# A change to a kernel

A Trainium2 kernel in raw Bass. Each change is traced through the code before it is run; then its result is given, and at the end why.

## The inputs

From the reference program:

~~~python
D_MODEL = 1024
BATCH = 1
SEQ = 256
DEPTH = 1
HEAD_DIM = 64
N_Q_HEADS = D_MODEL // HEAD_DIM
N_KV_HEADS = N_Q_HEADS // 4
Q_PER_KV = N_Q_HEADS // N_KV_HEADS
ATTN_WIDTH = N_Q_HEADS * HEAD_DIM
KV_WIDTH = N_KV_HEADS * HEAD_DIM
WINDOW = 128
ATTN_BLOCK = 128
ROPE_THETA = 10000.0
CONV_WIDTH = D_MODEL
CONV_KERNEL = 3
N_BRANCH = 2
IN_WIDTH = ATTN_WIDTH + 2 * KV_WIDTH + 3 * CONV_WIDTH + N_BRANCH * D_MODEL
N_EXPERTS = 32
TOP_K = 4
D_FF = D_MODEL
SWIGLU_LIMIT = 7.0
SWIGLU_ALPHA = 1.702
MOE_BLOCK = 128
RMS_EPS = 1e-5
kernel_name = "hybrid_swa_shortconv_moe_block"
_drawn_inputs = setup_inputs
def setup_inputs(seed: int = 0) -> dict:
    key = jax.random.key(seed)
    ks = jax.random.split(key, 20)
    f32 = jnp.float32
    nrm = lambda k, shape, s: jax.random.normal(k, shape, f32) * s
    L = DEPTH
    return {
        "x": nrm(ks[0], (BATCH, SEQ, D_MODEL), 1.0),
        "g_mix": 1.0 + nrm(ks[1], (L, D_MODEL), 0.02),
        "w_in": nrm(ks[2], (L, D_MODEL, IN_WIDTH), D_MODEL ** -0.5),
        "b_in": nrm(ks[3], (L, IN_WIDTH), 0.02),
        "sinks": nrm(ks[4], (L, N_Q_HEADS), 0.5),
        "w_conv": nrm(ks[5], (L, CONV_KERNEL, CONV_WIDTH), CONV_KERNEL ** -0.5),
        "w_attn_o": nrm(ks[6], (L, ATTN_WIDTH, D_MODEL), ATTN_WIDTH ** -0.5),
        "w_conv_o": nrm(ks[7], (L, CONV_WIDTH, D_MODEL), CONV_WIDTH ** -0.5),
        "w_out": nrm(ks[8], (L, D_MODEL, D_MODEL), D_MODEL ** -0.5),
        "g_ffn": 1.0 + nrm(ks[9], (L, D_MODEL), 0.02),
        "w_router": nrm(ks[10], (L, D_MODEL, N_EXPERTS), D_MODEL ** -0.5),
        "b_router": nrm(ks[11], (L, N_EXPERTS), 0.01),
        "w_gate": nrm(ks[12], (L, N_EXPERTS, D_MODEL, D_FF), D_MODEL ** -0.5),
        "b_gate": nrm(ks[13], (L, N_EXPERTS, D_FF), 0.02),
        "w_up": nrm(ks[14], (L, N_EXPERTS, D_MODEL, D_FF), D_MODEL ** -0.5),
        "b_up": nrm(ks[15], (L, N_EXPERTS, D_FF), 0.02),
        "w_down": nrm(ks[16], (L, N_EXPERTS, D_FF, D_MODEL), D_FF ** -0.5),
        "b_down": nrm(ks[17], (L, N_EXPERTS, D_MODEL), 0.02),
        "g_final": 1.0 + nrm(ks[18], (D_MODEL,), 0.02),
    }
def setup_inputs(seed=0):
    import zlib
    import numpy as np
    out = dict(_drawn_inputs(seed))
    spreads = {}
    factors = {'sinks': 4.911, 'b_gate': 6.776, 'b_up': 8.0, 'b_down': 6.53, 'g_final': 2.902}
    for name, (base, spread) in spreads.items():
        noise = np.random.default_rng([zlib.crc32(name.encode()), seed]).standard_normal(out[name].shape)
        drawn = base * np.exp(spread * noise) if base else spread * noise
        out[name] = __import__('jax').numpy.asarray(drawn.astype(out[name].dtype))
    for name, factor in factors.items():
        out[name] = (out[name] * factor).astype(out[name].dtype)
    return out
~~~

## The kernel

This version passes the check below. Parts that the changes do not touch are left out, as marked.

~~~python
from contextlib import ExitStack
import concourse.bass as bass
import numpy as np
from concourse import mybir
F32 = mybir.dt.float32
F32R = mybir.dt.float32r
BF16 = mybir.dt.bfloat16
I32 = mybir.dt.int32
U32 = mybir.dt.uint32
ALU = mybir.AluOpType
ACT = mybir.ActivationFunctionType
AX = mybir.AxisListType
P = 128
D = 1024
KB = D // P
T = 256
TT = T // P
HD = 64
NQ = D // HD
NKV = NQ // 4
NE = 32
TOPK = 4
EPS = 1e-5
LIMIT, ALPHA = 7.0, 1.702
CW = 64
CAP = 64
NJ = T * TOPK // CAP - 1
NK = T // CAP - 1
NEVER = 999.0
MASKED = -3.0e38
PW = 256
NIN = 6 * NKV + 2
NP1 = NIN + 12
RING1 = 3
RUN = 4
RUNS = KB // RUN
RING = 32 // RUN
AREAS = RUN // 2
PHYS = [2, 3, 4, 5, 1, 0, 6, 7]
EP = 3 * RUNS
UNROLL = 4
assert EP * UNROLL % RING == 0 and NE % UNROLL == 0
C_ID, C_TRI, C_ONE, C_M0, C_M1 = 0, 128, 256, 384, 512
C_IOTA = 768
C_COS, C_SIN = 832, 1088
C_COL = 1344
C_UP = 1346
C_SEL = 1410
C_W = 1442
# ... lines 50 to 70 left out
    def __init__(self, eng, sem):
        self.eng, self.sem, self.n, self.base = eng, sem, 0, 0
    def link(self, ins):
        ins.then_inc(self.sem, 1)
        self.n += 1
        self.eng.wait_ge(self.sem, self.base + self.n)
    def begin_loop(self, i, per_turn):
        self.at, self.per_turn, self.before = self.n, per_turn, self.base
        self.base = self.before + i * per_turn
    def end_loop(self, turns):
        assert self.n - self.at == self.per_turn, (self.n - self.at, self.per_turn)
        self.base = self.before
        self.n = self.at + self.per_turn * turns
def hybrid_block(nc, A, out):
    ctx = ExitStack()
    with ctx:
        def sb(name, shape, dt=F32):
            return ctx.enter_context(nc.sbuf_tensor(name, shape, dt))
        def sem(name):
            return ctx.enter_context(nc.semaphore(name))
# ... lines 91 to 96 left out
        ph1_at = -(-nc.sbuf_base // 32) * 32
        h2b = sb("h2b", [P, 3, TT, D], BF16)
# ... lines 99 to 101 left out
        wr = sb("wr", [P, KB, NE])
        bias3 = sb("bias3", [3 * NE, 2, D], BF16)
        pick = sb("pick", [3 * NE, NE], BF16)
        chosen = sb("chosen", [3 * NE, CW], BF16)
        work = sb("work", [P, 5120])
# ... lines 107 to 112 left out
        G = sb("G", [P, TT, CW], BF16)
# ... lines 114 to 120 left out
        psum = ctx.enter_context(nc.psum_tensor("psum", [P, 8, 512], F32))
        def slot(s):
            return ring[:, s // AREAS, (s % AREAS) * KB * PW:(s % AREAS + 1) * KB * PW]
        def parts(name, at, shape):
            return nc.alloc_sbuf_tensor_at(name, shape, F32R, offset=at)
        def at_slot(s):
            return ring_at + s * KB * PW * 4
# ... lines 128 to 132 left out
        mH, mL = parts("mH", mt_at, [P, KB, T]), parts("mL", normed_at, [P, KB, T])
# ... lines 134 to 137 left out
        ph1 = nc.alloc_sbuf_tensor_at("ph1", [P, 3072], F32, offset=ph1_at)
        kT = ph1[:, 0:512].rearrange("p (b t) -> p b t", b=2)
        V = ph1[:, 512:1024].rearrange("p (a c) -> p a c", a=TT)
# ... lines 141 to 149 left out
        xT = work[:, 0:2048].rearrange("p (k t) -> p k t", k=KB)
        squares = [work[:, at:at + PW] for at in (2048, 2304, 3584, 3840, 4096, 4352, 4608, 4864)]
        Gw = work[:, 0:256].rearrange("p (t h c) -> p t h c", t=TT, h=2)
        S = work[:, 256:512]
        xe = work[:, 512:1024].rearrange("p (k c) -> p k c", k=KB)
        gm = work[:, 1024:1536]
        sg = work[:, 1536:2048]
        uc = work[:, 2048:2560]
        act = work[:, 2560:3072]
        act_runs = act.rearrange("p (h i r) -> p h i r", i=P, r=RUN)
        aT = work[:, 3072:3584].rearrange("p (k c) -> p k c", k=KB)
        bdn = normed[0:NE, 0, :]
        bias = work[0:3 * NE, 0:2048].rearrange("p (m n) -> p m n", m=2)
        ysb = work[:, 3584:4096]
        onehot = work[:, 4096:4352].rearrange("p (t k e) -> p t k e", t=TT, k=TOPK)
        lg = work[:, 4352:4416].rearrange("p (t e) -> p t e", t=TT)
        top8 = work[:, 4416:4432].rearrange("p (t k) -> p t k", t=TT)
        topf = work[:, 4432:4448].rearrange("p (t k) -> p t k", t=TT)
        topw = work[:, 4448:4456].rearrange("p (t k) -> p t k", t=TT)
# ... lines 169 to 185 left out
        g1T, bT, wcT, g2T = parT[:, 0:8], parT[:, 8:60], parT[:, 60:84], parT[:, 84:92]
        piece_full = [sem(f"piece_full{s}") for s in range(RING1)]
        slot_full = [sem(f"slot_full{s}") for s in range(RING)]
        weights_used = sem("weights_used")
        x_in, par_in, cst_in, small_in = sem("x_in"), sem("par_in"), sem("cst_in"), sem("small_in")
        picked, pick_ready = sem("picked"), sem("pick_ready")
        bias_in, bias_cut, bias_rest = sem("bias_in"), sem("bias_cut"), sem("bias_rest")
        dve_step, act_step, pool_step = sem("dve_step"), sem("act_step"), sem("pool_step")
        ssq_ready, ms_ready, rstd_ready, normed_ready = (sem("ssq_ready"), sem("ms_ready"), sem("rstd_ready"),
                                                         sem("normed_ready"))
        par_turned, par_ready, x_turned, hT_ready = sem("par_turned"), sem("par_ready"), sem("x_turned"), sem("hT_ready")
        blocks_done = sem("blocks_done")
        wH_ready = sem("wH_ready")
# ... lines 199 to 201 left out
        raw_ready, kz_ready = sem("raw_ready"), sem("kz_ready")
# ... lines 203 to 208 left out
        pT_turned, pT_ready, o_ready = sem("pT_turned"), sem("pT_ready"), sem("o_ready")
        branch_read, merged_ready, x1_ready = sem("branch_read"), sem("merged_ready"), sem("x1_ready")
        x1_turned, xT_ready, logits_ready = sem("x1_turned"), sem("xT_ready"), sem("logits_ready")
        xg_ready, high_ready, rest_ready, mid_ready, low_ready = (sem("xg_ready"), sem("high_ready"), sem("rest_ready"),
                                                                  sem("mid_ready"), sem("low_ready"))
# ... lines 214 to 225 left out
        def pieces(w):
            return w.rearrange("(k p) n -> p k n", p=P)
# ... lines 228 to 230 left out
        KCOL, VCOL = D // PW, D // PW + 1
        first = (D + 512) // PW
        CB, CC, CX, GA, GC = (first + 4 * n for n in range(5))
        body_cols = [0, CC, CX, CB, GA, GC]
        def phys(r):
            return PHYS[r]
        block = ctx.enter_context(nc.Block())
        @block.sync
        def _(sp):
            def load1(s, src):
                sp.dma_start(slot(s).rearrange("p (k n) -> p k n", k=KB), src).then_inc(piece_full[s], 16)
            sp.dma_start(xres[:, :, :], A["x"][0].rearrange("(t p) d -> p t d", p=P)).then_inc(x_in, 16)
            load1(0, w_in[:, :, KCOL * PW:(KCOL + 1) * PW])
            load1(1, w_in[:, :, VCOL * PW:(VCOL + 1) * PW])
            load1(2, w_in[:, :, 0:PW])
            def slot_split(n):
                sp.wait_ge(wL0_ready, n + (1 - RING1))
                sp.wait_ge(wL1_ready, n + (1 - RING1))
            ahead = [(0, 1), (0, 2), (0, 3), (0, 4), (0, 5), (1, 0)]
            with sp.Fori(0, NKV - 1) as i:
                for at, (later, c) in enumerate(ahead):
                    slot_split(i * 6 + (3 + at))
                    load1((3 + at) % RING1, w_in[:, :, bass.ds(i * PW + (body_cols[c] + later) * PW, PW)])
            n = NIN - 5
            tail = [w_in[:, :, (body_cols[c] + NKV - 1) * PW:(body_cols[c] + NKV) * PW] for c in range(1, 6)]
            tail += [w[:, :, i * PW:(i + 1) * PW] for i in range(NKV) for w in (w_co, w_ao)]
            tail += [w_o[:, :, i * PW:(i + 1) * PW] for i in range(NKV)]
            for nth, src in enumerate(tail):
                if nth == 7:
                    sp.wait_ge(o_ready, NKV)
                    for m, name in enumerate(("b_up", "b_gate")):
                        for part in range(3):
                            sp.dma_start(bias[part * NE:(part + 1) * NE, m, :], A[name][0]).then_inc(bias_in, 16)
                slot_split(n)
                load1(n % RING1, src)
                n += 1
            def load_expert(e, c, wait):
                for r in range(EP):
                    s = phys((c * EP + r) % RING)
                    wait(r, s)
                    src = experts[r // RUNS][bass.ds(e, 1), :, r % RUNS, :, :]
                    sp.dma_start(ring[:, s, :], src.rearrange("a p r n -> p (a r n)")).then_inc(slot_full[s], 16)
            def expert_turn(it, first):
                for c in range(UNROLL):
                    def wait(r, s):
                        p = c * EP + r
                        if not (first and p < RING):
                            sp.wait_ge(weights_used, it * (UNROLL * EP) + (p + 1 - RING))
                        else:
                            for area in range(s * AREAS, (s + 1) * AREAS):
                                if area < RING1:
                                    slot_split(max(n for n in range(NP1) if n % RING1 == area) + RING1)
                                elif area < 12:
                                    sp.wait_ge(blocks_done, 2 * (NIN + 2 * NKV))
                                    sp.wait_ge(merged_ready, NKV)
                                else:
                                    sp.wait_ge(blocks_done, 2 * NP1)
                    load_expert(it * UNROLL + c, c, wait)
            expert_turn(0, True)
# ... lines 290 to 293 left out
            with sp.If(nov > 0):
                sp.wait_ge(ov_dve, 3)
                with sp.Fori(0, nov) as j:
                    sp.wait_ge(scattered, j + (NE + 1))
                    e = sp.value_load(eid[0:1, bass.ds(j, 1)], min_val=0, max_val=NE - 1)
                    load_expert(e, 0, lambda r, s: None)
            sp.wait_ge(out_ready, 2)
            sp.dma_start(out[0].rearrange("(t p) d -> p t d", p=P), normed[:, :, :]).then_inc(out_done, 16)
            sp.wait_ge(out_done, 16)
        @block.tensor
        def _(pe):
            def bank(b, lo=0, n=512):
                return psum[:, b, lo:lo + n]
            def project_T(b, n, par, src):
                high, low = src
                for m in range(2):
                    pe.wait_ge((wL0_ready, wL1_ready)[m], n + 1)
                    for k in range(KB):
                        for w, x in ((wH, low), (wH, high), (wL, high)):
                            mm = pe.matmul(bank(b, m * T, T), w[:, par, m, k, :], x[:, k, :],
                                           start=(k == 0 and x is low), stop=(k == KB - 1 and w is wL))
                    mm.then_inc(blocks_done, 1)
            def project(b, n, par, src):
                high, low = src
                pe.wait_ge(wL0_ready, n + 1)
                pe.wait_ge(wL1_ready, n + 1)
                for t in range(TT):
                    for k in range(KB):
                        for x, w in ((low, wH), (high, wH), (high, wL)):
                            mm = pe.matmul(bank(b, t * PW, PW).rearrange("p (m n) -> p m n", m=2),
                                           x[:, k, t * P:(t + 1) * P], w[:, par, :, k, :],
                                           start=(k == 0 and x is low), stop=(k == KB - 1 and w is wL))
                mm.then_inc(blocks_done, 2)
            def turn_normed(done):
                for k in range(KB):
                    for t in range(TT):
                        tr = pe.transpose(bank(3 + k // 2, (k % 2) * T + t * P, P), normed[:, t, k * P:(k + 1) * P], ident)
                    if k % 2:
                        tr.then_inc(done, 1)
# ... lines 333 to 392 left out
            def turn_x1(i):
                pe.wait_ge(x1_ready, i + 1)
                if i == 3:
                    pe.wait_ge(xT_ready, 1)
                for k in range(2):
                    for t in range(TT):
                        at = i * PW + k * P
                        tr = pe.transpose(bank(3 + i % 3, k * T + t * P, P), xres[:, t, at:at + P], ident)
                tr.then_inc(x1_turned, 1)
            def route(i):
                pe.wait_ge(xT_ready, i + 1)
                for k in range(2 * i, 2 * i + 2):
                    for t in range(TT):
                        mm = pe.matmul(bank(7 - t, 0, NE), xT[:, k, t * P:(t + 1) * P], wr[:, k, :],
                                       start=(k == 0), stop=(k == KB - 1))
                if i == NKV - 1:
                    mm.then_inc(logits_ready, 1)
            pe.wait_ge(merged_ready, NKV)
            for i in range(NKV):
                if i == 3:
                    pe.wait_ge(x1_ready, 1)
                project(n % 3, n, n % 2, (mH, mL))
                n += 1
                if i >= 2:
                    route(i - 2)
                if i >= 1:
                    turn_x1(i - 1)
            route(2)
            turn_x1(3)
            route(3)
            pe.wait_ge(M_ready, 1)
            one16, tr16 = tri16[:, P:2 * P], tri16[:, 0:P]
            pe.matmul(bank(7, 64, NE), tr16, Mb[:, 0, :], start=True, stop=True)
            pe.matmul(bank(7, 96, NE), one16, Mb[:, 0, :], start=True, stop=False)
            pe.matmul(bank(7, 96, NE), tr16, Mb[:, 1, :], start=False, stop=True)
            pe.matmul(bank(7, 128, NE), one16, Mb[:, 0, :], start=True, stop=False)
            pe.matmul(bank(7, 128, NE), one16, Mb[:, 1, :], start=False, stop=True).then_inc(ranks_ready, 1)
            def gather(nth):
                pe.wait_ge(G_ready, nth + 1)
                for k in range(KB):
                    for t in range(TT):
                        for part in range(3):
                            mm = pe.matmul(bank(6, k * CW, CW), h2b[:, part, t, k * P:(k + 1) * P], G[:, t, :],
                                           start=(t == 0 and part == 0), stop=(t == TT - 1 and part == 2))
                mm.then_inc(gathered, 1)
            def spread_r(nth, b=7):
                pe.wait_ge(Gr_ready, nth + 1)
                for t in range(TT):
                    mm = pe.matmul(bank(b, 256, CW), ones, Gr[:, t, :], start=(t == 0), stop=(t == TT - 1))
                mm.then_inc(slot_r_done, 1)
            def wide(b, src, c, first_r, uses, bias_of):
                if bias_of is not None:
                    for h in range(2):
                        pe.matmul(psum[64 * h:64 * h + 64, b, :], chosen[:, :], bias3[:, bias_of, h * 512:(h + 1) * 512],
                                  start=True, stop=False, tile_position=(0, 64 * h))
                for r in range(first_r, first_r + RUNS):
                    s = phys((c * EP + r) % RING)
                    pe.wait_ge(slot_full[s], uses(c * EP + r))
                    w = ring[:, s, :].rearrange("p (k n) -> p k n", k=RUN)
                    for k2 in range(RUN):
                        k = RUN * (r % RUNS) + k2
                        for h in range(2):
                            mm = pe.matmul(psum[64 * h:64 * h + 64, b, :], src[:, k, :], w[:, k2, h * 512:(h + 1) * 512],
                                           start=(bias_of is None and k == 0), stop=(k == KB - 1),
                                           tile_position=(0, 64 * h))
                    mm.then_inc(weights_used, 1)
            def scatter(nth, chunk):
                pe.wait_ge(ysb_ready, chunk)
                pe.wait_ge(S_ready, chunk)
                for t in range(TT):
                    for h in range(2):
                        mm = pe.matmul(bank(2 * t + h), S[64 * h:64 * h + 64, t * P:(t + 1) * P],
                                       ysb[64 * h:64 * h + 64, :], start=False, stop=False, skip_group_check=True,
                                       tile_position=(64 * h, 0))
                mm.then_inc(scattered, 1)
            def turn_weights(j):
                pe.wait_ge(Gw_ready, j + 1)
                for t in range(TT):
                    tr = pe.transpose(bank(4, t * P, P), Gw[:, t, :, :].rearrange("p h c -> p (h c)"), ident)
                tr.then_inc(S_turned, 1)
            def turn_act(j):
                pe.wait_ge(act_ready, j + 1)
                for b in range(4):
                    tr = pe.transpose(bank(5, b * P, P), act_runs[:, b // RUN, :, b % RUN], ident)
                tr.then_inc(act_turned, 1)
# ... lines 478 to 490 left out
            def expert(j, c, uses):
                pe.wait_ge(xe_ready, j + 1)
                pe.wait_ge(picked, j + 1)
                if j is not first_expert:
                    pe.wait_ge(S_ready, j)
                wide(4, xe, c, 0, uses, 0)
                wide(5, xe, c, RUNS, uses, 1)
                if j is first_expert:
                    spread_down_bias()
                else:
                    scatter(j, j)
                gather(j + 1)
                spread_r(j + 1)
                turn_act(j)
                turn_weights(j)
                pe.wait_ge(aT_ready, j + 1)
                wide(7, aT, c, 2 * RUNS, uses, None)
            pe.wait_ge(low_ready, NKV)
            gather(0)
            pe.wait_ge(bias_rest, 2)
            spread_r(0, 5)
            first_expert = 0
            for c in range(UNROLL):
                expert(c, c, lambda p: 16 * (p // RING + 1))
            first_expert = None
            with pe.Fori(1, NE // UNROLL) as it:
                def uses(p):
                    return it * (16 * UNROLL * EP // RING) + 16 * (p // RING + 1)
# ... lines 519 to 542 left out
                    def uses(p):
                        return j * 16 + 16 * (NE * EP // RING + 1)
# ... lines 545 to 556 left out
        def _(act_e):
# ... lines 558 to 567 left out
            def square_sums(col):
                for t in range(TT):
                    nc.scalar.activation(normed[:, t, :], xres[:, t, :], ACT.Square,
                                         accum_out=small[:, col + t:col + t + 1]).then_inc(ssq_ready, 1)
            def split_high(n, s, uses, par, fresh=False):
                act_e.wait_ge(piece_full[s], uses)
                for m in range(2):
                    if not fresh:
                        act_e.wait_ge(blocks_done, n * 2 + (m - 3))
                    nc.scalar.copy(wH[:, par, m, :, :],
                                   slot(s).rearrange("p (k n) -> p k n", k=KB)[:, :, m * P:(m + 1) * P],
                                   ).then_inc(wH_ready, 1)
            def split_high_in_turn(i, c):
                split_high(i * 6 + (2 + c), (2 + c) % RING1, i * 32 + 16 * ((2 + c) // RING1 + 1), c % 2)
# ... lines 582 to 602 left out
            with act_e.Fori(0, NKV) as i:
# ... lines 604 to 628 left out
                act_e.wait_ge(z_ready, i + 1)
                nc.scalar.copy(zH[:, bass.ds(i * 2, 2), :], ycv).then_inc(zH_ready, 1)
                for which, b, col, due in ((ga, 0, GA, 7), (gc, 1, GC, 8)):
                    act_e.wait_ge(blocks_done, i * 12 + 2 * due)
# ... lines 633 to 637 left out
                    if which is ga:
                        split_high_in_turn(i, 6)
                        act_e.wait_ge(pT_turned, i + 1)
                        nc.scalar.copy(pT[:, 0:4, :].rearrange("p n q -> p (n q)"), psum[:, 3, :]).then_inc(pT_ready, 1)
                        nc.scalar.copy(pT[:, 4:12, :].rearrange("p n q -> p (n q)"),
                                       psum[:, 4:6, :].rearrange("p b n -> p (b n)")).then_inc(pT_ready, 1)
                act_e.wait_ge(o_ready, i + 1)
                nc.scalar.copy(aH[:, bass.ds(i * 2, 2), :].rearrange("p m t -> p (m t)"),
                               psum[:, 6, :]).then_inc(aH_ready, 1)
                act_e.wait_ge(u_ready, i + 1)
            for n in range(NIN, NIN + 2 * NKV):
                if n == NIN + 2:
                    act_e.wait_ge(bias_in, 16 * 6)
                    nc.scalar.copy(bias3[:, :, :], bias).then_inc(bias_cut, 1)
                if n == NIN + 6:
                    act_e.wait_ge(bias_rest, 1)
                    nc.scalar.copy(bias3[0:2 * NE, :, :], bias[0:2 * NE]).then_inc(bias_cut, 1)
                if n + 1 < NP1:
                    split_high(n + 1, (n + 1) % RING1, 16 * ((n + 1) // RING1 + 1), (n + 1) % 2)
                i, second = (n - NIN) // 2, (n - NIN) % 2
                if second and i < NKV:
                    act_e.wait_ge(msum_ready, i + 1)
                    nc.scalar.copy(mH[:, 2 * i:2 * i + 2, :], raw).then_inc(mH_ready, 1)
            def cut_high(i):
                act_e.wait_ge(xg_ready, i + 1)
                at = slice(32 * i, 32 * i + 32)
                nc.scalar.copy(h2k[:, 0, :, at], xg[:, i % 2].rearrange("p t k i -> p (t k) i")).then_inc(high_ready, 1)
            def cut_mid(i):
                act_e.wait_ge(rest_ready, i + 1)
                at = slice(32 * i, 32 * i + 32)
                nc.scalar.copy(h2k[:, 1, :, at], xg[:, i % 2].rearrange("p t k i -> p (t k) i")).then_inc(mid_ready, 1)
            def copy_r(nth, b=7):
                act_e.wait_ge(slot_r_done, nth + 1)
                nc.scalar.copy(slot_r, psum[:, b, 256:256 + CW]).then_inc(slot_r_ready, 1)
            for i in range(NKV):
                if i < NKV - 1:
                    n = NIN + 2 * NKV + i
                    split_high(n + 1, (n + 1) % RING1, 16 * ((n + 1) // RING1 + 1), (n + 1) % 2)
                act_e.wait_ge(x1_ready, i + 1)
                for t in range(TT):
                    nc.scalar.activation(squares[TT * i + t], xres[:, t, i * PW:(i + 1) * PW], ACT.Square,
                                         accum_out=small[:, 12 + 4 * t + i:13 + 4 * t + i]).then_inc(ssq_ready, 1)
                cut_high(i)
                if i < NKV - 1:
                    act_e.wait_ge(x1_turned, i + 1)
                    nc.scalar.copy(xT[:, 2 * i:2 * i + 2, :].rearrange("p k t -> p (k t)"),
                                   psum[:, 3 + i % 3, :]).then_inc(xT_ready, 1)
                cut_mid(i)
            act_e.wait_ge(blocks_done, 2 * NP1)
            act_e.dma_start(bdn, A["b_down"][0]).then_inc(bdn_in, 16)
            act_e.dma_start(gbc[:, :], A["g_final"].rearrange("(a d) -> a d", a=1).partition_broadcast(P)).then_inc(gfin_in, 16)
            act_e.wait_ge(shifted_ready, 1)
            nc.scalar.activation(topw, topw, ACT.Exp).then_inc(topexp_ready, 1)
            def take_act(j):
                act_e.wait_ge(act_turned, j + 1)
                nc.scalar.copy(aT.rearrange("p (h b) c -> p b h c", h=2),
                               psum[:, 5, :].rearrange("p (b h c) -> p b h c", b=4, h=2)).then_inc(aT_ready, 1)
            def take_y(used):
                act_e.wait_ge(weights_used, used)
                nc.scalar.copy(ysb, psum[:, 7, :]).then_inc(ysb_ready, 1)
            def squash(j):
                act_e.wait_ge(gmin_ready, j + 1)
                nc.scalar.activation(sg, gm, ACT.Sigmoid, scale=ALPHA).then_inc(sig_ready, 1)
            copy_r(0, 5)
            act_e.wait_ge(wT_turned, 1)
            nc.scalar.copy(wT[:, :], psum[0:NE, 6, 0:256]).then_inc(wT_ready, 1)
            with act_e.Fori(0, NE // UNROLL) as it:
                for c in range(UNROLL):
# ... lines 706 to 721 left out
        def _(dve):
            v = nc.vector
            steps = Steps(dve, dve_step)
            def ms(col):
                v.tensor_scalar(small[:, col + 2:col + 4], small[:, col:col + 2], 1.0 / D, EPS, ALU.mult,
                                ALU.add).then_inc(ms_ready, 1)
            def rotate(dst):
                for quarter in range(4):
                    a, b = 32 * quarter, 32 * (quarter ^ 1)
                    ins = v.tensor_copy(swp[a:a + 32, :, :], raw[b:b + 32, :, :])
                steps.link(ins)
                cos = cst[:, C_COS:C_COS + T].unsqueeze(1).broadcast_to([P, 2, T])
                sin = cst[:, C_SIN:C_SIN + T].unsqueeze(1).broadcast_to([P, 2, T])
                v.tensor_tensor(dst, raw, cos, ALU.mult)
                steps.link(v.tensor_tensor(swp, swp, sin, ALU.mult))
                v.tensor_tensor(dst, dst, swp, ALU.add).then_inc(rotated, 1)
            def split_low(n, par):
                dve.wait_ge(wH_ready, n * 2 + 2)
                s = (n if isinstance(n, int) else par[0]) % RING1
                p2 = n % 2 if isinstance(n, int) else par[1]
                v.tensor_tensor(wL[:, p2, 1, :, :], slot(s).rearrange("p (k n) -> p k n", k=KB)[:, :, P:2 * P],
                                wH[:, p2, 1, :, :].bitcast(F32), ALU.subtract).then_inc(wL1_ready, 1)
            def split_low_in_turn(i, c):
                split_low(i * 6 + (2 + c), (2 + c, c % 2))
# ... lines 746 to 754 left out
            for t in range(TT):
                v.tensor_scalar(normed[:, t, :], xres[:, t, :], small[:, 4 + t:5 + t], None, ALU.mult).then_inc(normed_ready, 1)
            dve.wait_ge(par_turned, 1)
            v.tensor_copy(parT[:, :], psum[:, 7, 0:92]).then_inc(par_ready, 1)
            dve.wait_ge(par_ready, 1)
            for k in range(KB):
                dve.wait_ge(hH_ready, 2 * (k // 2) + 2)
                v.scalar_tensor_tensor(hL[:, k, :], psum[:, 3 + k // 2, (k % 2) * T:(k % 2 + 1) * T], g1T[:, k:k + 1],
                                       hH[:, k, :].bitcast(F32), ALU.mult, ALU.subtract).then_inc(hT_ready, 1)
                if k == 1:
                    split_low(0, None)
            split_low(1, None)
            split_low(2, None)
            dve.wait_ge(raw_ready, 1)
            rotate(kT)
            dve.wait_ge(blocks_done, 4)
            dve.wait_ge(small_in, 16 * 5)
            v.tensor_tensor(V, psum[:, 6, :].rearrange("p (t c) -> p t c", t=TT), bv.unsqueeze(1).broadcast_to([P, TT, PW]),
                            ALU.add).then_inc(bank6_read, 1)
            with dve.Fori(0, NKV) as i:
                steps.begin_loop(i, 10)
                split_low_in_turn(i, 1)
                dve.wait_ge(raw_ready, i + 2)
                rotate(q)
                split_low_in_turn(i, 2)
                dve.wait_ge(scores_ready, i + 1)
# ... lines 781 to 792 left out
                v.tensor_tensor(small[:, 32:40].rearrange("p (t h) -> p t h", t=TT), sink, mx, ALU.subtract)
                v.tensor_scalar(small[:, 16:24], small[:, 8:16], -1.0, None, ALU.mult).then_inc(max_ready, 1)
                split_low_in_turn(i, 3)
                dve.wait_ge(blocks_done, i * 12 + 10)
# ... lines 797 to 826 left out
                v.tensor_tensor(aL[:, bass.ds(i * 2, 2), :].rearrange("p m t -> p (m t)"), psum[:, 6, :],
                                aH[:, bass.ds(i * 2, 2), :].rearrange("p m t -> p (m t)").bitcast(F32),
                                ALU.subtract).then_inc(bank6_read, 1)
                dve.wait_ge(zL_ready, i + 1)
                steps.end_loop(NKV)
            dve.wait_ge(gates_ready, 2 * NKV)
            n = NIN
            flat = lambda x: x.rearrange("p m t -> p (m t)")
            for i in range(NKV):
                if i:
                    dve.wait_ge(merged_ready, i)
                for gate, tmp in ((gc, raw), (ga, swp)):
                    split_low(n + 1, None)
                    dve.wait_ge(blocks_done, 2 * (n + 1))
                    v.tensor_tensor(flat(tmp), psum[:, n % 3, :], flat(gate[:, 2 * i:2 * i + 2, :]), ALU.mult).then_inc(branch_read, 1)
                    n += 1
                dve.wait_ge(branch_read, 2 * (i + 1))
                v.tensor_tensor(raw, raw, swp, ALU.add).then_inc(msum_ready, 1)
                dve.wait_ge(mH_ready, i + 1)
                v.tensor_tensor(mL[:, 2 * i:2 * i + 2, :], raw, mH[:, 2 * i:2 * i + 2, :].bitcast(F32),
                                ALU.subtract).then_inc(merged_ready, 1)
            dve.wait_ge(merged_ready, NKV)
            dve.wait_ge(bias_rest, 2)
            v.tensor_tensor(wr[:, :, :], wr[:, :, :], g2T.unsqueeze(2).broadcast_to([P, KB, NE]), ALU.mult)
            def scale_x1(i):
                if i >= 2:
                    dve.wait_ge(low_ready, i - 1)
                dve.wait_ge(x1_ready, i + 1)
                for t in range(TT):
                    at = slice(i * PW, (i + 1) * PW)
                    ins = v.tensor_tensor(xg[:, i % 2, t].rearrange("p k i -> p i k"),
                                          xres[:, t, at].rearrange("p (i k) -> p i k", k=KB),
                                          gbc[:, at].rearrange("p (i k) -> p i k", k=KB), ALU.mult)
                ins.then_inc(xg_ready, 1)
            def rest_of(i):
                dve.wait_ge(high_ready, i + 1)
                dve.wait_ge(xg_ready, i + 1)
                flat = xg[:, i % 2].rearrange("p t k i -> p (t k) i")
                v.tensor_tensor(flat, flat, h2k[:, 0, :, 32 * i:32 * i + 32], ALU.subtract).then_inc(rest_ready, 1)
            for i in range(NKV):
                if n + 1 < NP1:
                    split_low(n + 1, None)
                dve.wait_ge(blocks_done, 2 * (n + 1))
                xs = xres[:, :, i * PW:(i + 1) * PW]
                v.tensor_tensor(xs, psum[:, n % 3, :].rearrange("p (t c) -> p t c", t=TT), xs, ALU.add).then_inc(x1_ready, 1)
                n += 1
                scale_x1(i)
                if i < NKV - 1:
                    rest_of(i)
            dve.wait_ge(x1_turned, NKV)
            v.tensor_copy(xT[:, 6:8, :].rearrange("p k t -> p (k t)"), psum[:, 3, :]).then_inc(xT_ready, 1)
            dve.wait_ge(ssq_ready, 2 + 2 * NKV)
            steps.link(v.tensor_reduce(small[:, 6:8], small[:, 12:20].rearrange("p (t i) -> p t i", t=TT), AX.X, ALU.add))
            ms(6)
# ... lines 881 to 890 left out
            v.tensor_tensor(topw, top8[:, :, 0:TOPK], top8[:, :, 0:1].broadcast_to([P, TT, TOPK]),
                            ALU.subtract).then_inc(shifted_ready, 1)
            for t in range(TT):
                ins = v.max_index(topi[:, t, :], top8[:, t, :], lg[:, t, :])
# ... lines 895 to 908 left out
            def one_hot(nth, table, at):
                if not isinstance(nth, int):
                    dve.wait_ge(gathered, nth)
                for t in range(TT):
                    ins = v.tensor_scalar(G[:, t, :], iota, table[:, t, at], None, ALU.is_equal)
                ins.then_inc(G_ready, 1)
                if not isinstance(nth, int):
                    dve.wait_ge(slot_r_done, nth)
                for t in range(TT):
                    ins = v.tensor_scalar(Gr[:, t, :], iota, table[:, t, at], small[:, 10 + t:11 + t], ALU.is_equal, ALU.mult)
                ins.then_inc(Gr_ready, 1)
# ... lines 920 to 931 left out
            def one_hot_weights(j, table, weights, at):
                for t in range(TT):
                    ins = v.tensor_scalar(Gw[:, t, :, :], iota.unsqueeze(1).broadcast_to([P, 2, CW]), table[:, t, at],
                                          weights[:, t, at], ALU.is_equal, ALU.mult)
                ins.then_inc(Gw_ready, 1)
            def swiglu(j, used):
                dve.wait_ge(weights_used, used + RUNS)
                v.tensor_scalar(uc, psum[:, 4, :], LIMIT, -LIMIT, ALU.min, ALU.max)
                dve.wait_ge(weights_used, used + 2 * RUNS)
                v.tensor_scalar(gm, psum[:, 5, :], LIMIT, None, ALU.min).then_inc(gmin_ready, 1)
                dve.wait_ge(gmin_ready, j + 1)
                v.scalar_tensor_tensor(uc, uc, 1.0, gm, ALU.add, ALU.mult)
                dve.wait_ge(sig_ready, j + 1)
                steps.link(v.tensor_copy(small[:, 60:61], small[:, 0:1]))
                v.tensor_tensor(act, uc, sg, ALU.mult).then_inc(act_ready, 1)
            def take_weights(j):
                dve.wait_ge(S_turned, j + 1)
                v.tensor_copy(S, psum[:, 4, 0:256]).then_inc(S_ready, 1)
            def take_xe(nth):
                dve.wait_ge(gathered, nth + 1)
                dve.wait_ge(slot_r_ready, nth + 1)
                v.tensor_tensor(xe, psum[:, 6, :].rearrange("p (k c) -> p k c", k=KB),
                                slot_r.unsqueeze(1).broadcast_to([P, KB, CW]), ALU.mult).then_inc(xe_ready, 1)
# ... lines 955 to 1015 left out
        def _(pool):
            g = nc.gpsimd
            def rstd(nth, col):
                pool.wait_ge(ms_ready, nth)
                g.tensor_tensor(small[:, col + 4:col + 6], small[:, col + 2:col + 4],
                                cst[:, C_COL + 1:C_COL + 2].broadcast_to([P, 2]), ALU.pow).then_inc(rstd_ready, 1)
# ... lines 1022 to 1024 left out
            def split_low(n, s, par):
                pool.wait_ge(wH_ready, n * 2 + 1)
                g.tensor_tensor(wL[:, par, 0, :, :], slot(s).rearrange("p (k n) -> p k n", k=KB)[:, :, 0:P],
                                wH[:, par, 0, :, :].bitcast(F32), ALU.subtract).then_inc(wL0_ready, 1)
            for n in range(3):
                split_low(n, n, n % 2)
            with pool.Fori(0, NKV) as i:
                for c in range(1, 7):
                    split_low(i * 6 + (2 + c), (2 + c) % RING1, c % 2)
                    if c == 2:
                        pool.wait_ge(bank6_read, i + 1)
                        g.tensor_copy(vcur, V[:, :, bass.ds(i * HD, HD)]).then_inc(vcur_ready, 1)
                    if c == 5:
                        pool.wait_ge(zH_ready, i + 1)
                        g.tensor_tensor(zL[:, bass.ds(i * 2, 2), :], ycv, zH[:, bass.ds(i * 2, 2), :].bitcast(F32),
                                        ALU.subtract).then_inc(zL_ready, 1)
            def low_of(i):
                pool.wait_ge(mid_ready, i + 1)
                at = slice(32 * i, 32 * i + 32)
                g.tensor_tensor(h2k[:, 2, :, at], xg[:, i % 2].rearrange("p t k i -> p (t k) i"), h2k[:, 1, :, at],
                                ALU.subtract).then_inc(low_ready, 1)
            for n in range(NIN + 1, NP1):
                split_low(n, n % RING1, n % 2)
                if n > NIN + 2 * NKV + 1:
                    low_of(n - NIN - 2 * NKV - 2)
                if n == NIN + 4:
                    pool.wait_ge(bias_cut, 1)
                    g.tensor_tensor(bias[0:2 * NE], bias[0:2 * NE], bias3[0:2 * NE, :, :], ALU.subtract).then_inc(bias_rest, 1)
                if n == NIN + 9:
                    pool.wait_ge(bias_cut, 2)
                    pool.wait_ge(bias_rest, 1)
                    g.tensor_tensor(bias3[0:NE, :, :], bias[0:NE], bias3[0:NE, :, :], ALU.subtract).then_inc(bias_rest, 1)
            low_of(NKV - 2)
            rstd(2, 6)
            low_of(NKV - 1)
            def choose(e, nth):
                pool.wait_ge(gathered, nth)
                g.tensor_copy(chosen[:, :], pick[:, bass.ds(e, 1)].broadcast_to([3 * NE, CW])).then_inc(picked, 1)
            pool.wait_ge(pick_ready, 1)
            with pool.Fori(0, NE) as j:
                choose(j, j + 1)
            pool.wait_ge(nov_ready, 1)
            nov = pool.value_load(novt[0:1, 0:1], min_val=0, max_val=NJ)
            with pool.If(nov > 0):
                pool.wait_ge(ov_dve, 3)
                with pool.Fori(0, nov) as j:
                    e = pool.value_load(eid[0:1, bass.ds(j, 1)], min_val=0, max_val=NE - 1)
                    choose(e, j + (NE + 2))
            rstd(3, 48)
_INS = ["x", "g_mix", "w_in", "b_in", "sinks", "w_conv", "w_attn_o", "w_conv_o", "w_out", "g_ffn", "w_router", "b_router",
        "w_gate", "b_gate", "w_up", "b_up", "w_down", "b_down", "g_final"]
def kernel(**inputs):
# ... lines 1077 to 1082 left out
    for name, a in given.items():
        arrays[f"in_{name}"] = a
        args[name] = nc.dram_tensor(f"in_{name}", a.shape, mybir.dt.from_np(a.dtype), kind="ExternalInput").ap()
    out = nc.dram_tensor("out_0", (1, T, D), F32, kind="ExternalOutput").ap()
# ... lines 1087 to 1090 left out
~~~

## The check

Each version is built for the chip and then run in the instruction-level simulator with its race detector on. The run must end, and the outputs must be finite and agree with the reference within bounds. A version can fail by a data race, a semaphore race, a deadlock, NaN or inf, wrong values, a read of memory that it has not written, or a refusal by the build. The simulator fills memory that was never written with NaN and refuses most reads of bytes that still belong to an earlier tile.

## Change 1, to the kernel above

~~~diff
--- before.py
+++ after.py
@@ -29,6 +29,7 @@
 NEVER = 999.0
 MASKED = -3.0e38
 PW = 256
+BQ = D // 4
 NIN = 6 * NKV + 2
 NP1 = NIN + 12
 RING1 = 3
@@ -159,7 +160,8 @@
         act_runs = act.rearrange("p (h i r) -> p h i r", i=P, r=RUN)
         aT = work[:, 3072:3584].rearrange("p (k c) -> p k c", k=KB)
         bdn = normed[0:NE, 0, :]
-        bias = work[0:3 * NE, 0:2048].rearrange("p (m n) -> p m n", m=2)
+        bias = ph1[:, 0:2 * BQ].rearrange("p (m c) -> p m c", m=2)
+        bcut = nc.alloc_sbuf_tensor_at("bcut", [P, 3, 2, BQ], BF16, offset=ph1_at + 4 * 512)
         ysb = work[:, 3584:4096]
         onehot = work[:, 4096:4352].rearrange("p (t k e) -> p t k e", t=TT, k=TOPK)
         lg = work[:, 4352:4416].rearrange("p (t e) -> p t e", t=TT)
@@ -189,7 +191,7 @@
         weights_used = sem("weights_used")
         x_in, par_in, cst_in, small_in = sem("x_in"), sem("par_in"), sem("cst_in"), sem("small_in")
         picked, pick_ready = sem("picked"), sem("pick_ready")
-        bias_in, bias_cut, bias_rest = sem("bias_in"), sem("bias_cut"), sem("bias_rest")
+        bias_in, bias_cut, bias_rest, bias_out = sem("bias_in"), sem("bias_cut"), sem("bias_rest"), sem("bias_out")
         dve_step, act_step, pool_step = sem("dve_step"), sem("act_step"), sem("pool_step")
         ssq_ready, ms_ready, rstd_ready, normed_ready = (sem("ssq_ready"), sem("ms_ready"), sem("rstd_ready"),
                                                          sem("normed_ready"))
@@ -256,14 +258,18 @@
             tail += [w[:, :, i * PW:(i + 1) * PW] for i in range(NKV) for w in (w_co, w_ao)]
             tail += [w_o[:, :, i * PW:(i + 1) * PW] for i in range(NKV)]
             for nth, src in enumerate(tail):
-                if nth == 7:
-                    sp.wait_ge(o_ready, NKV)
+                if nth == 5:
+                    sp.wait_ge(kz_ready, 1 + 2 * NKV)
                     for m, name in enumerate(("b_up", "b_gate")):
-                        for part in range(3):
-                            sp.dma_start(bias[part * NE:(part + 1) * NE, m, :], A[name][0]).then_inc(bias_in, 16)
+                        sp.dma_start(bias[:, m, :], A[name][0].rearrange("e (q c) -> (e q) c", c=BQ)).then_inc(bias_in, 16)
                 slot_split(n)
                 load1(n % RING1, src)
                 n += 1
+            sp.wait_ge(bias_rest, 2)
+            for part in range(3):
+                for quarter in range(4):
+                    sp.dma_start(bias3[(2 - part) * NE:(3 - part) * NE, :, quarter * BQ:(quarter + 1) * BQ],
+                                 bcut[quarter:P:4, part, :, :]).then_inc(bias_out, 16)
             def load_expert(e, c, wait):
                 for r in range(EP):
                     s = phys((c * EP + r) % RING)
@@ -313,11 +319,13 @@
                             mm = pe.matmul(bank(b, m * T, T), w[:, par, m, k, :], x[:, k, :],
                                            start=(k == 0 and x is low), stop=(k == KB - 1 and w is wL))
                     mm.then_inc(blocks_done, 1)
-            def project(b, n, par, src):
+            def project(b, n, par, src, between=None):
                 high, low = src
                 pe.wait_ge(wL0_ready, n + 1)
                 pe.wait_ge(wL1_ready, n + 1)
                 for t in range(TT):
+                    if t and between is not None:
+                        between()
                     for k in range(KB):
                         for x, w in ((low, wH), (high, wH), (high, wL)):
                             mm = pe.matmul(bank(b, t * PW, PW).rearrange("p (m n) -> p m n", m=2),
@@ -411,13 +419,10 @@
             for i in range(NKV):
                 if i == 3:
                     pe.wait_ge(x1_ready, 1)
-                project(n % 3, n, n % 2, (mH, mL))
+                project(n % 3, n, n % 2, (mH, mL), None if i == 0 else lambda: turn_x1(i - 1))
                 n += 1
-                if i >= 2:
-                    route(i - 2)
                 if i >= 1:
-                    turn_x1(i - 1)
-            route(2)
+                    route(i - 1)
             turn_x1(3)
             route(3)
             pe.wait_ge(M_ready, 1)
@@ -507,8 +512,8 @@
                 wide(7, aT, c, 2 * RUNS, uses, None)
             pe.wait_ge(low_ready, NKV)
             gather(0)
-            pe.wait_ge(bias_rest, 2)
             spread_r(0, 5)
+            pe.wait_ge(bias_out, 16 * 12)
             first_expert = 0
             for c in range(UNROLL):
                 expert(c, c, lambda p: 16 * (p // RING + 1))
@@ -646,12 +651,13 @@
                                psum[:, 6, :]).then_inc(aH_ready, 1)
                 act_e.wait_ge(u_ready, i + 1)
             for n in range(NIN, NIN + 2 * NKV):
-                if n == NIN + 2:
-                    act_e.wait_ge(bias_in, 16 * 6)
-                    nc.scalar.copy(bias3[:, :, :], bias).then_inc(bias_cut, 1)
-                if n == NIN + 6:
-                    act_e.wait_ge(bias_rest, 1)
-                    nc.scalar.copy(bias3[0:2 * NE, :, :], bias[0:2 * NE]).then_inc(bias_cut, 1)
+                if n in (NIN + 2, NIN + 4):
+                    part = (n - NIN - 2) // 2
+                    if part == 0:
+                        act_e.wait_ge(bias_in, 16 * 2)
+                    else:
+                        act_e.wait_ge(bias_rest, 1)
+                    nc.scalar.copy(bcut[:, part, :, :], bias).then_inc(bias_cut, 1)
                 if n + 1 < NP1:
                     split_high(n + 1, (n + 1) % RING1, 16 * ((n + 1) // RING1 + 1), (n + 1) % 2)
                 i, second = (n - NIN) // 2, (n - NIN) % 2
@@ -669,19 +675,25 @@
             def copy_r(nth, b=7):
                 act_e.wait_ge(slot_r_done, nth + 1)
                 nc.scalar.copy(slot_r, psum[:, b, 256:256 + CW]).then_inc(slot_r_ready, 1)
+            def split_piece(n):
+                split_high(n, n % RING1, 16 * (n // RING1 + 1), n % 2)
+            def turn_piece(i):
+                act_e.wait_ge(x1_turned, i + 1)
+                nc.scalar.copy(xT[:, 2 * i:2 * i + 2, :].rearrange("p k t -> p (k t)"),
+                               psum[:, 3 + i % 3, :]).then_inc(xT_ready, 1)
+            n = NIN + 2 * NKV
+            split_piece(n + 1)
+            act_e.wait_ge(bias_out, 16 * 12)
             for i in range(NKV):
-                if i < NKV - 1:
-                    n = NIN + 2 * NKV + i
-                    split_high(n + 1, (n + 1) % RING1, 16 * ((n + 1) // RING1 + 1), (n + 1) % 2)
+                if i < NKV - 2:
+                    split_piece(n + i + 2)
                 act_e.wait_ge(x1_ready, i + 1)
                 for t in range(TT):
                     nc.scalar.activation(squares[TT * i + t], xres[:, t, i * PW:(i + 1) * PW], ACT.Square,
                                          accum_out=small[:, 12 + 4 * t + i:13 + 4 * t + i]).then_inc(ssq_ready, 1)
                 cut_high(i)
                 if i < NKV - 1:
-                    act_e.wait_ge(x1_turned, i + 1)
-                    nc.scalar.copy(xT[:, 2 * i:2 * i + 2, :].rearrange("p k t -> p (k t)"),
-                                   psum[:, 3 + i % 3, :]).then_inc(xT_ready, 1)
+                    turn_piece(i)
                 cut_mid(i)
             act_e.wait_ge(blocks_done, 2 * NP1)
             act_e.dma_start(bdn, A["b_down"][0]).then_inc(bdn_in, 16)
@@ -771,6 +783,7 @@
             dve.wait_ge(small_in, 16 * 5)
             v.tensor_tensor(V, psum[:, 6, :].rearrange("p (t c) -> p t c", t=TT), bv.unsqueeze(1).broadcast_to([P, TT, PW]),
                             ALU.add).then_inc(bank6_read, 1)
+            v.tensor_tensor(wr[:, :, :], wr[:, :, :], g2T.unsqueeze(2).broadcast_to([P, KB, NE]), ALU.mult)
             with dve.Fori(0, NKV) as i:
                 steps.begin_loop(i, 10)
                 split_low_in_turn(i, 1)
@@ -835,6 +848,13 @@
             for i in range(NKV):
                 if i:
                     dve.wait_ge(merged_ready, i)
+                if i == 1:
+                    dve.wait_ge(bias_cut, 1)
+                    v.tensor_tensor(bias, bias, bcut[:, 0, :, :], ALU.subtract).then_inc(bias_rest, 1)
+                if i == 3:
+                    dve.wait_ge(bias_cut, 2)
+                    dve.wait_ge(bias_rest, 1)
+                    v.tensor_tensor(bcut[:, 2, :, :], bias, bcut[:, 1, :, :], ALU.subtract).then_inc(bias_rest, 1)
                 for gate, tmp in ((gc, raw), (ga, swp)):
                     split_low(n + 1, None)
                     dve.wait_ge(blocks_done, 2 * (n + 1))
@@ -846,8 +866,6 @@
                 v.tensor_tensor(mL[:, 2 * i:2 * i + 2, :], raw, mH[:, 2 * i:2 * i + 2, :].bitcast(F32),
                                 ALU.subtract).then_inc(merged_ready, 1)
             dve.wait_ge(merged_ready, NKV)
-            dve.wait_ge(bias_rest, 2)
-            v.tensor_tensor(wr[:, :, :], wr[:, :, :], g2T.unsqueeze(2).broadcast_to([P, KB, NE]), ALU.mult)
             def scale_x1(i):
                 if i >= 2:
                     dve.wait_ge(low_ready, i - 1)
@@ -863,14 +881,15 @@
                 dve.wait_ge(xg_ready, i + 1)
                 flat = xg[:, i % 2].rearrange("p t k i -> p (t k) i")
                 v.tensor_tensor(flat, flat, h2k[:, 0, :, 32 * i:32 * i + 32], ALU.subtract).then_inc(rest_ready, 1)
+            split_low(n + 1, None)
             for i in range(NKV):
-                if n + 1 < NP1:
-                    split_low(n + 1, None)
                 dve.wait_ge(blocks_done, 2 * (n + 1))
                 xs = xres[:, :, i * PW:(i + 1) * PW]
                 v.tensor_tensor(xs, psum[:, n % 3, :].rearrange("p (t c) -> p t c", t=TT), xs, ALU.add).then_inc(x1_ready, 1)
                 n += 1
                 scale_x1(i)
+                if n + 1 < NP1:
+                    split_low(n + 1, None)
                 if i < NKV - 1:
                     rest_of(i)
             dve.wait_ge(x1_turned, NKV)
@@ -1047,13 +1066,6 @@
                 split_low(n, n % RING1, n % 2)
                 if n > NIN + 2 * NKV + 1:
                     low_of(n - NIN - 2 * NKV - 2)
-                if n == NIN + 4:
-                    pool.wait_ge(bias_cut, 1)
-                    g.tensor_tensor(bias[0:2 * NE], bias[0:2 * NE], bias3[0:2 * NE, :, :], ALU.subtract).then_inc(bias_rest, 1)
-                if n == NIN + 9:
-                    pool.wait_ge(bias_cut, 2)
-                    pool.wait_ge(bias_rest, 1)
-                    g.tensor_tensor(bias3[0:NE, :, :], bias[0:NE], bias3[0:NE, :, :], ALU.subtract).then_inc(bias_rest, 1)
             low_of(NKV - 2)
             rstd(2, 6)
             low_of(NKV - 1)
~~~

### Trace

1. Hunks in order.
   - `BQ = 256`.
   - `bias` moves from `work` to `ph1[:, 0:512]`. New `bcut` is BF16 [128,3,2,256] at `ph1_at + 2048`.
   - New semaphore `bias_out`.
   - SP: two bias loads at `nth == 5`, gated by `kz_ready`; twelve copies from `bcut` to `bias3` after the tail.
   - PE: `project` takes `between`; `turn_x1` moves inside `project`; `route` moves one trip earlier; the bias wait becomes `bias_out`, after `spread_r(0, 5)`.
   - ACT: two copies into `bcut`; `split_piece` runs one piece ahead; a `bias_out` wait precedes the x1 loop.
   - DVE: the `wr` scaling moves early; two bias subtractions are added; `split_low` is reordered.
   - Pool: both bias subtractions are removed.

2. Bytes. `bias` is 512 F32, ph1 bytes 0 to 2048, exactly `kT`. `bcut` is 3·2·256·2 = 3072 bytes, so ph1 bytes 2048 to 5120, columns 512 to 1280. That is all of `V` plus columns 1024 to 1280, whose names are in left-out lines. `h2b` is 3·2·1024·2 = 12288 bytes, the size of `ph1`, and starts at about the same base, so it lies over both new views.

3. Is `kT` dead when the loads start? SP runs `sp.wait_ge(kz_ready, 1 + 2 * NKV)`, 9. The increments of `kz_ready` are left out; the name and count suggest one setup increment plus two per trip, the last made when `kT` has been consumed. Could this wait block its own producer? Tail entries 0 to 4 are pieces 21 to 25, already issued. The held piece is 26, wanted by `split_high_in_turn(3, 6)`, at the gate `ga` stage. Scores for trip 3 come after `split_low_in_turn(i, 2)`, well before that. No cycle shows.

4. Is `V` dead when ACT writes `bcut` at n=28? The last printed V read is Pool's `vcur` copy in trip 3, which increments `vcur_ready`. ACT has passed `o_ready` 4, which depends on the attention product that consumes `vcur`; its PE lines are left out. Columns 1024 to 1280 cannot be settled from print. `raw` and `swp` are still live in the merge, so they would conflict if placed there, but no printed line puts them there.

5. Bias chain with numbers. `A["b_up"][0]` [32,1024] becomes [128,256], partition 4e+q. Two DMAs give `bias_in` 32, and ACT waits 32 at n=28, then writes part 0 (`bias_cut` 1). DVE at i=1 waits 1, subtracts into `bias` (`bias_rest` 1). ACT at n=30 waits `bias_rest` 1 and writes part 1 (`bias_cut` 2). DVE at i=3 waits both and writes part 2 (`bias_rest` 2). Each write after a read has a wait. ACT reaches n=28 after `msum_ready` 1 from DVE i=0, and n=30 after `msum_ready` 2 from i=1, which follows the first subtraction. No ring of waits.

6. Copies out. `bcut[quarter:P:4, part, :, :]` has 32 partitions for each quarter (1, 5, …, 125 for quarter 1), shape [32,2,256], equal to the destination. Part 0 goes to rows 64:96, part 1 to 32:64, part 2 to 0:32, the same high, middle, low placement as the removed code. The partition step sits in dim 0, while the later dims stay inside the row, so the Trainium skill's rule for SBUF-side DMA patterns, that the partition comes from dim 0, is kept. Both sides are BF16, so no cast is asked of the SP queue.

7. Do the copies race with `h2b`? The first overwrite is `cut_high(0)`, behind `act_e.wait_ge(bias_out, 16 * 12)`. Twelve DMAs share the semaphore, but 192 is their whole sum, so it cannot be met early. `cut_mid` follows on ACT and Pool's `low_of` follows `mid_ready`. PE reads `bias3` behind the same full count.

8. Does that ACT wait deadlock? SP reaches the copies after loading piece 37, which needs `wL0_ready` and `wL1_ready` 35, so pieces 0 to 34 split. Piece 34's high half is ACT's n=33 trip, and DVE's low half is the i=3 `ga` step. `bias_rest` 2 comes at DVE i=3. Before the wait ACT does `split_piece(35)`, needing `blocks_done` 67 and 68, the end of block 33. All of it precedes the wait.

9. PE loop, n=34 to 37, banks 1, 2, 0, 1. Trip 0 has no `between`. Trip 1: half 0 into bank 2, `turn_x1(0)` into bank 3 waiting `x1_ready` 1, half 1, then `route(0)` waiting `xT_ready` 1. Trip 3 reuses bank 1 behind `x1_ready` 1 and turns piece 2 into bank 5. The lambda's `i` is current because it is called inside that trip. The transposes clear bits only in banks 3 to 5, and the second half's start clears bits of a finished first half without touching its data.

10. Cross-engine trips. DVE splits 35 before the loop, 36 in i=0, 37 in i=1, none in i=2. ACT splits 35, 36, 37. Piece 36 needs `blocks_done` 70, block 34 finished. Piece 37 needs 72, block 35, which needs `x1_ready` 1. DVE `rest_of(0)` needs `high_ready` 1, made before ACT's piece 37, and DVE's `split_low(37)` comes after it. Pool: split 36, `low_of(0)`, split 37, `low_of(1)`. DVE `scale_x1(2)` needs `low_ready` 1, from `mid_ready` 1. PE trip 3 needs `wL0_ready` 38, Pool's split 37 after `low_of(0)`. Everything advances.

11. `xT_ready` has two writers. `route(2)` waits 3 before `turn_x1(3)`, and DVE's fourth copy waits `x1_turned` 4, so ACT's three increments always precede DVE's.

12. The moved `wr` scaling: `g2T` sits in `parT`, behind `par_ready`. The `wr` load is left out; `small_in` 80 is waited just above and is the likely cover. No `steps.link` is added, so the loop count of 10 holds. PE's read still follows through `x1_ready` and `xT_ready`.

13. Removed waits: DVE's `bias_rest` 2 guarded uses of the old `work` area; `bias` no longer lives there. Pool's waits leave with their operations. `xT` writes follow the x1 loop.

14. Weighing: no certain fault is found. The riskiest access is `bcut` and `bias` inside `ph1`/`h2b`. Its later end is closed by ACT's `bias_out` wait, and its `kT` end by `kz_ready` 9. Columns 1024 to 1280, the `kz_ready` total and the `wr` load stay unseen. The forecast is a pass, with a data race the main alternative.

Verdict before the run: it passes the check (chance of passing: 82 in 100).

### Result

The version passed the check. It also gave the right result on a Trainium2 chip.

## Why change 1 passed

A near version failed with a data race:

~~~text
RaceCondition: Single-core race (core 0)
WRITE(h2b) without proper synchronization with prior op READ(bcut_60) that updates bias_out to 16, but this WRITE only waited on bias_out >= 0. The prior op is SDMA packets on HWDGE queue of SP (qSPDynamicHW) engines 0,1,2,3,4,5,6,7,8,9,10,11,12,13,14,15 (#41 on engine 0).
Prior Instruction I-188 :  SP DMACopy wait:S[bias_rest]>=2 out=[dt.bfloat16@bias3_set+131072:[[2048, 32], [1024, 2], [1, 256]]] in=[dt.bfloat16@bcut_60_set:[[6144, 32], [256, 2], [1, 256]]] queue=qSPDynamicHW mode=Copy oob_is_err=True cce_op=AluOpType.bypass single_packet=False ant_dge_precooked=False  update:S[bias_out]+=16
[cut]
~~~

From that version to this one:

~~~diff
--- before.py
+++ after.py
@@ -684,4 +684,5 @@
             n = NIN + 2 * NKV
             split_piece(n + 1)
+            act_e.wait_ge(bias_out, 16 * 12)
             for i in range(NKV):
                 if i < NKV - 2:
~~~

`bcut` lies at ph1 bytes 2048 to 5120, and `h2b` (12288 bytes) lies over the same area. SP reads `bcut` in twelve DMAs issued only after piece 37. ACT soon writes that area again through `cut_high`. The reads were the place most likely to break.

The line that keeps it right is ACT's `act_e.wait_ge(bias_out, 16 * 12)` ahead of the x1 loop. Twelve copies add 16 each, so 192 arrives only when all have landed. `cut_mid` follows on ACT, and Pool's `low_of` waits `mid_ready`.

The near version differs by this line alone. Its message names a `WRITE(h2b)` against the read by I-188, the SP copy from `bcut_60` into `bias3` at +131072 (64 rows of 2048: part 0, quarter 0), and says the write waited on `bias_out >= 0`. The writing instruction is cut off; it is likely `cut_high(0)`. PE's own `bias_out` wait guards the reads of `bias3`, not this overwrite.

The rule, from the code and the message, is that a buffer read by DMA may be overwritten by a compute engine only after the completion of that DMA. The Trainium skill likewise says only the full count means the data has landed. The passing version also ran correctly on the chip; no chip run of the near version is shown.

The trace in hindsight. The forecast was right, and step 7 decided it: it named ACT's `bias_out` wait and counted 192 as the whole sum. Step 8 rightly shows that the wait makes no cycle: SP's last load needs 35, and `split_piece(35)` needs 67 and 68.

One false remark stands in step 13: "`xT` writes follow the x1 loop". ACT's three `turn_piece` copies run inside that loop; only DVE's fourth copy follows its own loop. Nothing rests on it, since `bias` has left `work`.

Steps 3, 4 and 12 rested on left-out lines: the `kz_ready` total, ph1 columns 1024 to 1280 and the `wr` load. The pass shows no checker fault in these three places.

To carry over. When a DMA source is placed in memory that a later buffer reuses, check that each engine that overwrites it waits for the full count of all those DMAs or follows an engine that has waited for it; a wait by the reader of the destination does not by itself cover an overwrite of the source by another engine.
